# A two-layer hybrid transformer: gated linear recurrence, then windowed attention

A Trainium2 kernel in Tile, and a series of changes to it. Each change is traced through the code, then its result is given.

The kernel keeps the residual stream of 512 prompt tokens and 8 sample tokens in `X` in SBUF and alternates a modulated RMS norm, a projection and a gated residual add. Projections run on TensorE as three matmuls per chunk over high and low F32R parts of the weights (`wsp`) and of the activations (`A`, `A2` or `u`). The first layer scans each head's gated recurrence by block doubling. The second computes K and V once, then attends over a 128-token window with sinks, and `sample_attention` handles the cached samples. Tiles come from pools with a fixed number of slots per tag; Tile orders engines by tracked reads and writes, and a slot passes on once all accessors of its tile are done.

## The inputs

The reference program's inputs, by name, type and shape:

~~~text
x_prompt: float32 [1, 512, 1024]
x_sample: float32 [8, 1, 1024]
c_prompt: float32 [1, 1024]
c_sample: float32 [8, 1024]
state_hgrn: float32 [1, 8, 8, 128, 128]
cache_k: float32 [8, 128, 4, 64]
cache_v: float32 [8, 128, 4, 64]
w_ada: float32 [2, 1024, 6144]
b_ada: float32 [2, 6144]
norm1_g: float32 [2, 1024]
norm2_g: float32 [2, 1024]
hg_w_in: float32 [1, 1024, 4096]
hg_w_out: float32 [1, 1024, 1024]
hg_lower_bounds: float32 [1, 1024]
hg_gn_g: float32 [1, 128]
kv_w_ada: float32 [1024, 2048]
kv_b_ada: float32 [2048]
kv_norm_g: float32 [1024]
w_kv: float32 [1024, 512]
k_norm_g: float32 [64]
w_q: float32 [1, 1024, 1024]
q_norm_g: float32 [1, 64]
sinks: float32 [1, 16]
w_o: float32 [1, 1024, 1024]
w_up: float32 [2, 1024, 4096]
w_down: float32 [2, 4096, 1024]
~~~

## The kernel

This version passes the check below.

~~~python
from contextlib import ExitStack
import concourse.bass as bass
import concourse.tile as tile
from concourse import mybir
from concourse.masks import make_identity
from concourse._compat import with_exitstack
F32 = mybir.dt.float32
F32R = mybir.dt.float32r
U32 = mybir.dt.uint32
AF = mybir.ActivationFunctionType
ALU = mybir.AluOpType
AX = mybir.AxisListType
P = 128
D = 1024
KT = D // P
L = 512
NS = 8
T = L + NS
HEADS = 8
NB = L // P
FF = 4096
NQ, NKV, HD = 16, 4, 64
GROUP = NQ // NKV
EPS = 1e-6
SCALE = 0.125
LEVELS = (1, 2, 4, 8, 16)
WB = 4
PRIO = 400
HALVES = ((0, 256), (256, 520))
SH1, SC1, G1, SH2, SC2, G2 = range(6)
KVSH, KVSC = 12, 13
def _ap(base, offset, dims):
    return bass.AP(base.tensor, base.offset + offset, [list(base.ap[0])] + [list(d) for d in dims])
@with_exitstack
def yoco_kernel(ctx: ExitStack, tc: tile.TileContext, I, O, dbg=None):
    nc = tc.nc
    pe, dve, act, pool, sp = nc.tensor, nc.vector, nc.scalar, nc.gpsimd, nc.sync
    def open_pool(stack, name, bufs=1, psum=False):
        if psum:
            return stack.enter_context(tc.tile_pool(name=name, bufs=bufs, space=bass.MemoryType.PSUM))
        return stack.enter_context(tc.tile_pool(name=name, bufs=bufs))
    cst = open_pool(ctx, "cst")
    wp = open_pool(ctx, "wp", 2)
    actp = open_pool(ctx, "actp")
    tmp = open_pool(ctx, "tmp", 4)
    adas = {}
    mmp = open_pool(ctx, "mmp", 4, psum=True)
    psp = open_pool(ctx, "psp", 4, psum=True)
    def ps():
        return psp.tile([P, 512], F32, name="ps")
    def mmt():
        return mmp.tile([P, 512], F32, name="mm")
    def dump(name, ap):
        if dbg is not None and name in dbg:
            sp.dma_start(out=dbg[name], in_=ap)
    ident = cst.tile([P, P], F32, name="ident")
    make_identity(nc, ident)
    ones = cst.tile([P, P], F32, name="ones")
    pool.memset(ones, 1.0)
    X = cst.tile([P, KT, T], F32, name="X")
    MOD = cst.tile([P, 14, KT, 9], F32, name="MOD")
    cT = cst.tile([P, KT, 32], F32, name="cT")
    BT = cst.tile([P, 112], F32, name="BT")
    GT = cst.tile([P, 49], F32, name="GT")
    lbt = cst.tile([P, 2, KT], F32, name="lbt")
    acc = cst.tile([P, 5 * P], F32, name="acc")
    pool.memset(acc[:, T:], 0.0)
    pool.memset(cT, 0.0)
    expo = cst.tile([P, 8], F32, name="expo")
    pool.memset(expo, -0.5)
    N1 = [GT[:, 8 * l:8 * l + 8] for l in range(2)]
    N2 = [GT[:, 16 + 8 * l:24 + 8 * l] for l in range(2)]
    KVN = GT[:, 32:40]
    GN = GT[:, 48:49]
    def bc(ap, axis, n):
        a = ap.unsqueeze(axis)
        s = list(a.shape)
        s[axis] = n
        return a.broadcast_to(s)
    def ada(vec, half):
        if vec < 12:
            src = I["w_ada"][vec // 6, :, (vec % 6) * D + half * 512:(vec % 6) * D + half * 512 + 512]
        else:
            src = I["kv_w_ada"][:, (vec - 12) * D + half * 512:(vec - 12) * D + half * 512 + 512]
        src = src.rearrange("(r k p) f -> r p k f", p=P, k=4)
        acc_ps = ps()
        for r in range(2):
            wt = adas["p"].tile([P, 4, 512], F32, name="adaw")
            sp.dma_start(out=wt, in_=src[r])
            for kk in range(4):
                pe.matmul(acc_ps[32 * kk:32 * kk + 32, :], cT[:, 4 * r + kk, :], wt[:, kk, :],
                          start=(r == 0), stop=(r == 1))
        sb = tmp.tile([P, 512], F32, name="adasb", bufs=1)
        act.copy(sb, acc_ps)
        tp = ps()
        for t in range(4):
            pe.transpose(out=tp[:, t * P:(t + 1) * P], in_=sb[:, t * P:(t + 1) * P], identity=ident)
        red = tmp.tile([P, 4, 9], F32, name="adared", bufs=1)
        dve.tensor_reduce(red, tp.rearrange("p (t g j) -> p t j g", t=4, g=4)[:, :, 0:9, :], axis=AX.X, op=ALU.add)
        ks = slice(half * 4, half * 4 + 4)
        b = BT[:, vec * 8 + half * 4:vec * 8 + half * 4 + 4]
        dst = MOD[:, vec, ks, :]
        dve.tensor_tensor(dst, red, bc(b, 2, 9), ALU.add)
        g = {SC1: N1[0], SC2: N2[0], 6 + SC1: N1[1], 6 + SC2: N2[1], KVSC: KVN}.get(vec)
        if g is not None:
            dve.scalar_tensor_tensor(dst, dst, 1.0, bc(g[:, ks], 2, 9), ALU.add, ALU.mult)
    def square_acc(j, h):
        a, b = HALVES[h]
        if j == 0:
            act.activation(acc[:, a:b], X[:, 0, a:b], AF.Square)
        else:
            sq = tmp.tile([P, 264], F32, name="sq", tag="t")
            act.activation(sq[:, 0:b - a], X[:, j, a:b], AF.Square)
            dve.tensor_tensor(acc[:, a:b], acc[:, a:b], sq[:, 0:b - a], ALU.add)
    def rstd_bcast(h):
        a, b = HALVES[h]
        t0, nt = ((0, 2), (2, 3))[h]
        pm = ps()
        for t in range(nt):
            pe.matmul(pm[:, t:t + 1], acc[:, (t0 + t) * P:(t0 + t + 1) * P], ones[:, 0:1], start=True, stop=True)
        rs = tmp.tile([P, 2, 3], F32, name="rs", bufs=2)
        dve.tensor_scalar(rs[:, 0, 0:nt], pm[:, 0:nt], 1.0 / D, EPS, ALU.mult, ALU.add)
        pool.tensor_tensor(rs[:, 1, 0:nt], rs[:, 0, 0:nt], expo[:, 0:nt], ALU.pow)
        dg = tmp.tile([P, 3, P], F32, name="dg", bufs=1)
        dve.tensor_tensor(dg[:, 0:nt], bc(ident, 1, nt), bc(rs[:, 1, 0:nt], 2, P), ALU.mult)
        rb = ps()
        pe.matmul(rb[:, 0:b - a], ones, dg.rearrange("p a b -> p (a b)")[:, 0:b - a], start=True, stop=True)
        return rb[:, 0:b - a]
    def split_into(dst_hi, dst_lo, src, lo_eng=None):
        act.copy(dst_hi, src)
        (lo_eng or dve).tensor_tensor(dst_lo, src, dst_hi.bitcast(F32), ALU.subtract)
    def modulate(A, rb, h, va, vb):
        a = HALVES[h][0]
        for j in range(KT):
            t = tmp.tile([P, 264], F32, name="h0", tag="t")[:, 0:256]
            dve.scalar_tensor_tensor(t, X[:, j, a:a + 256], MOD[:, va, j, 8:9], rb[:, 0:256], ALU.mult, ALU.mult)
            hi = A[:, 0, j, a:a + 256]
            act.activation(hi, t, AF.Identity, bias=MOD[:, vb, j, 8:9])
            dve.scalar_tensor_tensor(A[:, 1, j, a:a + 256], t, MOD[:, vb, j, 8:9], hi.bitcast(F32),
                                     ALU.add, ALU.subtract)
            if h and j == 0:
                hs = tmp.tile([P, KT, NS], F32, name="hs", bufs=1)
                dve.tensor_tensor(hs, X[:, :, L:T], MOD[:, va, :, 0:NS], ALU.mult)
                dve.tensor_tensor(hs, hs, bc(rb[:, 256:264], 1, KT), ALU.mult)
                dve.tensor_tensor(hs, hs, MOD[:, vb, :, 0:NS], ALU.add)
                split_into(A[:, 0, :, L:T], A[:, 1, :, L:T], hs)
    def new_A():
        return actp.tile([P, 2, KT, T], F32R, name="A")
    def load_w(src):
        nk, cols = src.shape[0] // P, src.shape[1]
        raw = wp.tile([P, 2048], F32, name="wraw")[:, 0:nk * cols].rearrange("p (k f) -> p k f", k=nk)
        sp.dma_start(out=raw, in_=src.rearrange("(k p) f -> p k f", p=P))
        return raw
    def split_w(raw, lo_eng=None):
        nk, cols = raw.shape[1], raw.shape[2]
        w = wp.tile([P, 2, 1024], F32R, name="wsp", bufs=WB)[:, :, 0:nk * cols]
        w = w.rearrange("p s (k f) -> p s k f", k=nk)
        split_into(w[:, 0], w[:, 1], raw, lo_eng)
        return w
    def mm_half(w, A, h, k0=0):
        a, b = HALVES[h]
        nk = w.shape[2]
        m = mmt()
        for k in range(nk):
            for wi, ai in ((0, 0), (0, 1), (1, 0)):
                pe.matmul(m[:, 0:b - a], w[:, wi, k, :], A[:, ai, k0 + k, a:b],
                          start=(k == 0 and wi == 0 and ai == 0), stop=(k == nk - 1 and wi == 1))
        return m[:, 0:b - a]
    def residual(m, j, h, vg):
        a = HALVES[h][0]
        xv = X[:, j, a:a + 256]
        dve.scalar_tensor_tensor(xv, m[:, 0:256], MOD[:, vg, j, 8:9], xv, ALU.mult, ALU.add)
        if h:
            t = tmp.tile([P, NS], F32, name="xst")
            dve.tensor_tensor(t, m[:, 256:264], MOD[:, vg, j, 0:NS], ALU.mult)
            dve.tensor_tensor(X[:, j, L:T], X[:, j, L:T], t, ALU.add)
    def project(wsrc, A, vg, k0=0, nk=KT, by_half=False, lo_eng=None, after=None):
        for hs in (((0,), (1,)) if by_half else ((0, 1),)):
            for s in range(4):
                raw = load_w(wsrc[k0 * P:(k0 + nk) * P, s * 256:(s + 1) * 256])
                for f in range(2):
                    w = split_w(raw[:, :, f * P:(f + 1) * P], lo_eng)
                    for h in hs:
                        residual(mm_half(w, A, h, k0), 2 * s + f, h, vg)
                        if after:
                            after(2 * s + f, h)
    def mlp(l, A, up, fill, after):
        U = {}
        def up_chunk(c):
            u = up.tile([P, 2, KT, T], F32R, name="u")
            for s in range(4):
                raw = load_w(I["w_up"][l, :, c * D + s * 256:c * D + (s + 1) * 256])
                for f in range(2):
                    w = split_w(raw[:, :, f * P:(f + 1) * P])
                    j = 2 * s + f
                    for h in range(2):
                        a, b = HALVES[h]
                        m = mm_half(w, A, h)
                        r = tmp.tile([P, 264], F32, name="rl", tag="t")[:, 0:b - a]
                        act.activation(r, m, AF.Relu)
                        dve.tensor_tensor(r, r, r, ALU.mult)
                        split_into(u[:, 0, j, a:b], u[:, 1, j, a:b], r)
                if fill:
                    ada(*fill.pop(0))
            U[c] = u
        def down_chunk(c):
            project(I["w_down"][l, c * D:(c + 1) * D, :], U.pop(c), 6 * l + G2, by_half=(c == 3 and l == 0),
                    after=after if c == 3 else None)
        up_chunk(0)
        for c in range(1, 4):
            up_chunk(c)
            down_chunk(c - 1)
        down_chunk(3)
    stA = ctx.enter_context(ExitStack())
    adas["p"] = open_pool(stA, "adaA", 1)
    with ExitStack() as st:
        sup = open_pool(st, "sup")
        keep = adas["p"]
        adas["p"] = open_pool(st, "adaS", 5)
        C = sup.tile([72, P], F32, name="C")
        sp.dma_start(out=C[0:64, :], in_=I["c_sample"].rearrange("j (k p) -> (j k) p", p=P))
        sp.dma_start(out=C[64:72, :], in_=I["c_prompt"].rearrange("j (k p) -> (j k) p", p=P))
        sig = sup.tile([72, P], F32, name="sig")
        act.activation(sig, C, AF.Sigmoid)
        dve.tensor_tensor(sig, sig, C, ALU.mult)
        p0 = ps()
        pe.transpose(out=p0[:, 0:72], in_=sig, identity=ident[0:72, 0:72])
        dve.tensor_copy(cT[:, :, 0:9], p0[:, 0:72].rearrange("p (j k) -> p k j", k=KT))
        BR = sup.tile([112, P], F32, name="BR")
        sp.dma_start(out=BR[0:96, :], in_=I["b_ada"].rearrange("l (r p) -> (l r) p", p=P))
        sp.dma_start(out=BR[96:112, :], in_=I["kv_b_ada"].rearrange("(r p) -> r p", p=P))
        GR = sup.tile([49, P], F32, name="GR")
        for r0, n in ((0, "norm1_g"), (16, "norm2_g"), (40, "hg_lower_bounds"), (48, "hg_gn_g")):
            src = I[n].rearrange("l (r p) -> (l r) p", p=P)
            sp.dma_start(out=GR[r0:r0 + src.shape[0], :], in_=src)
        sp.dma_start(out=GR[32:40, :], in_=I["kv_norm_g"].rearrange("(r p) -> r p", p=P))
        p1 = ps()
        pe.transpose(out=p1[:, 0:112], in_=BR, identity=ident[0:112, 0:112])
        pe.transpose(out=p1[:, 112:161], in_=GR, identity=ident[0:49, 0:49])
        dve.tensor_copy(BT, p1[:, 0:112])
        dve.tensor_copy(GT, p1[:, 112:161])
        for v in (SH1, SC1):
            ada(v, 0)
        xs = sup.tile([NS, D], F32, name="xs")
        sp.dma_start(out=xs, in_=I["x_sample"].rearrange("b t d -> (b t) d"))
        xt = sup.tile([P, NB, D], F32, name="xt")
        for n in range(NB):
            sp.dma_start(out=xt[:, n, :], in_=I["x_prompt"][0, n * P:(n + 1) * P, :])
        p2 = ps()
        for j in range(KT):
            pe.transpose(out=p2[:, j * NS:(j + 1) * NS], in_=xs[:, j * P:(j + 1) * P], identity=ident[0:NS, 0:NS])
        dve.tensor_copy(X[:, :, L:T], p2[:, 0:64].rearrange("p (j s) -> p j s", s=NS))
        for j in range(KT):
            pj = ps()
            for n in range(NB):
                pe.transpose(out=pj[:, n * P:(n + 1) * P], in_=xt[:, n, j * P:(j + 1) * P], identity=ident)
            dve.tensor_copy(X[:, j, 0:L], pj)
            for h in range(2):
                square_acc(j, h)
        for v in (SH1, SC1):
            ada(v, 1)
        lraw = GT[:, 40:48]
        lm = sup.tile([P, 4, KT], F32, name="lm")
        dve.tensor_copy(lm[:, 0], lraw)
        dve.tensor_tensor(lm[:, 1], lraw, lm[:, 0], ALU.subtract)
        act.activation(lm[:, 1], lm[:, 1], AF.Exp)
        dve.reciprocal(lm[:, 2], lm[:, 1])
        dve.tensor_tensor(lm[:, 3], lm[:, 1], lm[:, 2], ALU.mult)
        dve.tensor_tensor(lbt[:, 0], lm[:, 3], lm[:, 3], ALU.subtract)
        dve.tensor_scalar(lbt[:, 1], lbt[:, 0], -1.0, 1.0, ALU.mult, ALU.add)
        adas["p"] = keep
    A = new_A()
    for h in range(2):
        modulate(A, rstd_bcast(h), h, SC1, SH1)
    dump("X0", X)
    with ExitStack() as st:
        hg = open_pool(st, "hg")
        hg2 = open_pool(st, "hg2", 2)
        o32 = hg.tile([P, HEADS, T], F32, name="o32")
        masks = hg.tile([P, len(LEVELS), P], F32, name="masks")
        sp.dma_start(out=masks, in_=I["hg_masks"].rearrange("l s t -> s l t"))
        masks_u = masks.bitcast(U32)
        dlt = hg.tile([P, 10], F32, name="dlt")
        sp.dma_start(out=dlt, in_=I["hg_delta"])
        smps = [hg.tile([P, 3, 4, 32], F32, name=f"smp{i}") for i in range(2)]
        for t in smps:
            pool.memset(t, 0.0)
        fss = [hg.tile([P, 2, NS], F32, name=f"fs{i}") for i in range(2)]
        win = I["hg_w_in"][0]
        def proj(grp, head, act_A):
            w = split_w(load_w(win[:, grp * D + head * P:grp * D + (head + 1) * P]), pool)
            for h in range(2):
                yield HALVES[h], mm_half(w, act_A, h)
        def proj_head(hd):
            KQ = hg2.tile([P, 2, T], F32, name="KQ")
            E = hg2.tile([P, 2, T], F32, name="E")
            V = hg2.tile([P, T], F32, name="V")
            pool.memset(E[:, 0, 0:L], 1.0)
            for (a, b), m in proj(1, hd, A):
                with tc.high_priority(offset=PRIO):
                    s = hg2.tile([P, 264], F32, name="sg")[:, 0:b - a]
                    act.activation(s, m, AF.Sigmoid)
                    dve.tensor_scalar(E[:, 1, a:b], s, lbt[:, 1, hd:hd + 1], lbt[:, 0, hd:hd + 1], ALU.mult, ALU.add)
                    dve.tensor_scalar(KQ[:, 0, a:b], E[:, 1, a:b], -1.0, 1.0, ALU.mult, ALU.add)
            for (a, b), m in proj(0, hd, A):
                with tc.high_priority(offset=PRIO):
                    s = hg2.tile([P, 264], F32, name="sg")[:, 0:b - a]
                    act.activation(s, m, AF.Sigmoid)
                    dve.tensor_tensor(KQ[:, 1, a:b], m, s, ALU.mult)
            for (a, b), m in proj(2, hd, A):
                with tc.high_priority(offset=PRIO):
                    act.copy(V[:, a:b], m)
            i, smp, fs = hd % 2, smps[hd // 2 % 2], fss[hd // 2 % 2]
            pool.tensor_copy(smp[:, 0:2, i, 0:NS], KQ[:, :, L:T])
            pool.tensor_copy(smp[:, 2, i, 0:NS], V[:, L:T])
            pool.tensor_copy(fs[:, i, :], E[:, 1, L:T])
            return KQ, E, V
        def gram(lhs, rhs):
            g = ps()
            for c in range(NB):
                pe.matmul(g[:, c * P:(c + 1) * P], lhs[:, c * P:(c + 1) * P], rhs[:, c * P:(c + 1) * P],
                          start=True, stop=True)
            return g.rearrange("p (c t) -> p c t", c=NB)
        def scan_head(h, KQ, E, V):
            att = hg2.tile([P, NB, P], F32, name="att")
            vT = ps()
            for c in range(NB):
                pe.transpose(out=vT[:, c * P:(c + 1) * P], in_=V[:, c * P:(c + 1) * P], identity=ident)
            vts = hg2.tile([P, L], F32, name="vts", bufs=1)
            act.copy(vts, vT)
            g = gram(KQ[:, 0, :], KQ[:, 1, :])
            dve.tensor_tensor(att, g, bc(ident, 1, NB), ALU.mult)
            big = {}
            for li, m in enumerate((1, 2, 4, 8, 16, 32, 64)):
                nb = L // (2 * m)
                dims = [[2 * m, nb], [T + m, 2], [1, m]]
                QK = hg2.tile([P, L], F32, name="QK", bufs=3)
                dve.tensor_tensor(_ap(QK, 0, [[2 * m, nb], [m, 2], [1, m]]), _ap(KQ, 0, dims), _ap(E, 0, dims), ALU.mult)
                tot = _ap(E, T + 2 * m - 1, [[2 * m, nb], [-m, 2], [0, m]])
                dve.tensor_tensor(_ap(E, 0, dims), _ap(E, 0, dims), tot, ALU.mult)
                if m <= 16:
                    g = gram(QK, QK)
                    dve.copy_predicated(att, bc(masks_u[:, li, :], 1, NB), g)
                else:
                    big[m] = QK
            g = ps()
            for c in range(NB):
                q = big[64][:, c * P:(c + 1) * P]
                pe.matmul(g[0:64, c * 64:(c + 1) * 64], q[:, 0:64], q[:, 64:128], start=True, stop=True)
            for c in range(NB):
                for b in range(2):
                    q = big[32][:, c * P + 64 * b:c * P + 64 * b + 64]
                    pe.matmul(g[64 * b:64 * b + 32, 256 + c * 32:256 + (c + 1) * 32], q[:, 0:32], q[:, 32:64],
                              start=True, stop=True)
            act.copy(att[0:64, :, 64:128], g[0:64, 0:256].rearrange("p (c t) -> p c t", c=NB))
            for b in range(2):
                act.copy(att[64 * b:64 * b + 32, :, 64 * b + 32:64 * b + 64],
                         g[64 * b:64 * b + 32, 256:384].rearrange("p (c t) -> p c t", c=NB))
            dve.tensor_tensor(KQ[:, :, 0:L], KQ[:, :, 0:L], E[:, :, 0:L], ALU.mult)
            kT = ps()
            for c in range(NB):
                pe.transpose(out=kT[:, c * P:(c + 1) * P], in_=KQ[:, 0, c * P:(c + 1) * P], identity=ident)
            kts = hg2.tile([P, L], F32, name="kts", bufs=1)
            act.copy(kts, kT)
            kv = ps()
            for c in range(NB):
                pe.matmul(kv[:, c * P:(c + 1) * P], kts[:, c * P:(c + 1) * P], vts[:, c * P:(c + 1) * P],
                          start=True, stop=True)
            S = hg2.tile([P, NB, P], F32, name="S", bufs=1)
            act.copy(S[:, 0], kv[:, 0:P])
            for c in range(1, NB):
                dve.scalar_tensor_tensor(S[:, c], S[:, c - 1], E[:, 1, c * P + P - 1:c * P + P], kv[:, c * P:(c + 1) * P],
                                         ALU.mult, ALU.add)
            sp.dma_start(out=O["hg_p"][0, 0, h], in_=S[:, NB - 1])
            po = ps()
            for c in range(NB):
                cs = slice(c * P, (c + 1) * P)
                pe.matmul(po[:, cs], att[:, c, :], vts[:, cs], start=True, stop=(c == 0))
                if c:
                    pe.matmul(po[:, cs], KQ[:, 1, cs], S[:, c - 1], start=False, stop=True)
            sq = hg2.tile([P, NB, P], F32, name="osq", bufs=1)
            act.activation(sq, po.rearrange("p (c v) -> p c v", c=NB), AF.Square)
            ms = hg2.tile([P, NB], F32, name="oms")
            dve.tensor_reduce(ms, sq, axis=AX.X, op=ALU.add)
            dve.tensor_scalar(ms, ms, 1.0 / P, EPS, ALU.mult, ALU.add)
            pool.tensor_tensor(ms, ms, expo[:, 0:NB], ALU.pow)
            dve.tensor_tensor(sq, po.rearrange("p (c v) -> p c v", c=NB), bc(ms, 2, P), ALU.mult)
            pt = ps()
            for c in range(NB):
                pe.transpose(out=pt[:, c * P:(c + 1) * P], in_=sq[:, c, :], identity=ident)
            act.activation(o32[:, h, 0:L], pt, AF.Copy, scale=GN)
        def sample_pair(p):
            smp, fs = smps[p % 2], fss[p % 2]
            S = hg.tile([P, 2, NS, P], F32, name="Ss")
            for i in range(2):
                sp.dma_start(out=S[:, i], in_=I["state_hgrn"][0, :, 2 * p + i].rearrange("b d v -> d b v"))
            tp = ps()
            pe.transpose(out=tp[:, 0:P], in_=smp[:, 0].rearrange("p a b -> p (a b)"), identity=ident)
            pe.transpose(out=tp[:, P:2 * P], in_=smp[:, 2].rearrange("p a b -> p (a b)"), identity=ident)
            kT = hg2.tile([P, 2, P], F32, name="skT", bufs=1)
            dve.tensor_tensor(kT, bc(tp[:, 0:P], 1, 2), bc(dlt[:, 8:10], 2, P), ALU.mult)
            vx = hg2.tile([P, NS, P], F32, name="vx", bufs=1)
            dve.tensor_tensor(vx, bc(tp[:, P:2 * P], 1, NS), bc(dlt[:, 0:8], 2, P), ALU.mult)
            for i in range(2):
                pool.tensor_tensor(S[:, i], S[:, i], bc(fs[:, i], 2, P), ALU.mult)
                for b in range(2):
                    kv = ps()
                    pe.matmul(kv, kT[:, i, :], vx[:, 4 * b:4 * b + 4, :], start=True, stop=True)
                    sv = S[:, i, 4 * b:4 * b + 4, :]
                    dve.tensor_tensor(sv, sv, kv.rearrange("p (b v) -> p b v", b=4), ALU.add)
                sp.dma_start(out=O["hg_s"][0, :, 2 * p + i].rearrange("b d v -> d b v"), in_=S[:, i])
            oo = hg2.tile([P, NS, P], F32, name="vx", bufs=1)[0:64]
            for b in range(2):
                po = ps()
                for i in range(2):
                    pe.matmul(po[32 * i:32 * i + 32, :], smp[:, 1, i, :], S[:, i, 4 * b:4 * b + 4, :], start=True, stop=True)
                dve.tensor_tensor(oo[:, 4 * b:4 * b + 4, :], po[0:64, :].rearrange("p (b v) -> p b v", b=4),
                                  bc(dlt[0:64, 4 * b:4 * b + 4], 2, P), ALU.mult)
            od = hg2.tile([64, P], F32, name="od", bufs=1)
            dve.tensor_reduce(od, oo.rearrange("p b v -> p v b"), axis=AX.X, op=ALU.add)
            sq = hg2.tile([64, P], F32, name="odq", bufs=1)
            ms = hg2.tile([64, 1], F32, name="odm")
            act.activation(sq, od, AF.Square, accum_out=ms)
            dve.tensor_scalar(ms, ms, 1.0 / P, EPS, ALU.mult, ALU.add)
            pool.tensor_tensor(ms, ms, expo[0:64, 0:1], ALU.pow)
            dve.tensor_scalar(od, od, ms, None, ALU.mult)
            pt = ps()
            pe.transpose(out=pt[:, 0:64], in_=od, identity=ident[0:64, 0:64])
            act.activation(o32[:, 2 * p:2 * p + 2, L:T], pt[:, 0:64].rearrange("p (i r) -> p i r", i=2)[:, :, 0:NS],
                           AF.Copy, scale=GN)
        fillA = [(v, h) for v in (G1, SH2, SC2) for h in range(2)]
        for hd in range(HEADS):
            c = proj_head(hd)
            scan_head(hd, *c)
            if hd % 2:
                sample_pair(hd // 2)
            if hd > 1:
                ada(*fillA.pop(0))
        dump("o32", o32)
        for hd in range(HEADS):
            for (a, b), m in proj(3, hd, A):
                s = hg2.tile([P, 264], F32, name="sg")[:, 0:b - a]
                act.activation(s, m, AF.Sigmoid)
                dve.tensor_tensor(s, m, s, ALU.mult)
                pool.tensor_tensor(o32[:, hd, a:b], o32[:, hd, a:b], s, ALU.mult)
        A = new_A()
        for j in range(HEADS):
            split_into(A[:, 0, j, :], A[:, 1, j, :], o32[:, j, :])
        project(I["hg_w_out"][0], A, G1, by_half=True, after=square_acc)
    stA.close()
    dump("X1", X)
    with ExitStack() as st:
        up = open_pool(st, "up0", 2)
        adas["p"] = open_pool(st, "adaB", 2)
        A = new_A()
        for h in range(2):
            modulate(A, rstd_bcast(h), h, SC2, SH2)
        fill = [(v, h) for v in (G2, KVSC, KVSH, 6 + SC1, 6 + SH1, 6 + G1, 6 + SC2, 6 + SH2) for h in range(2)]
        mlp(0, A, up, fill, square_acc)
        for h in range(2):
            ada(6 + G2, h)
    dump("X2", X)
    with ExitStack() as st:
        at = open_pool(st, "at")
        at2 = open_pool(st, "at2", 2)
        A = new_A()
        A2 = at.tile([P, 2, KT, T], F32R, name="A2")
        for h in range(2):
            rb = rstd_bcast(h)
            modulate(A, rb, h, KVSC, KVSH)
            modulate(A2, rb, h, 6 + SC1, 6 + SH1)
        rope = at.tile([P, 2, 2, 5, HD], F32, name="rope")
        sp.dma_start(out=rope[:, 0], in_=I["rope"].rearrange("c (n p) d -> p c n d", p=P))
        amask = at.tile([P, 3, P], F32, name="amask")
        sp.dma_start(out=amask, in_=I["att_masks"].rearrange("c s t -> s c t"))
        gkq = at.tile([P, 2, HD], F32, name="gkq")
        sp.dma_start(out=gkq[:, 0], in_=I["k_norm_g"].partition_broadcast(P))
        sp.dma_start(out=gkq[:, 1], in_=I["q_norm_g"][0].partition_broadcast(P))
        snk = at.tile([P, NQ], F32, name="snk")
        sp.dma_start(out=snk, in_=I["sinks"][0].partition_broadcast(P))
        H2 = HD // 2
        for c in (1, 0):
            g = gkq[:, c]
            pool.tensor_tensor(rope[:, c, 0], rope[:, 0, 0], bc(g, 1, 5), ALU.mult)
            for z in range(2):
                pool.tensor_tensor(rope[:, c, 1, :, z * H2:(z + 1) * H2], rope[:, 0, 1, :, z * H2:(z + 1) * H2],
                                   bc(g[:, (1 - z) * H2:(2 - z) * H2], 1, 5), ALU.mult)
        def head_rms(src, nr, tag):
            s3 = src.rearrange("p (h d) -> p h d", d=HD)
            sq = at2.tile([P, 256], F32, name="hsq")
            sqv = sq[0:nr].rearrange("p (h d) -> p h d", d=HD)
            act.activation(sqv, s3, AF.Square)
            ms = at2.tile([P, 4], F32, name=tag, bufs=4)
            m = ms[0:nr]
            dve.tensor_reduce(m, sqv, axis=AX.X, op=ALU.add)
            dve.tensor_scalar(m, m, 1.0 / HD, EPS, ALU.mult, ALU.add)
            pool.tensor_tensor(m, m, expo[0:nr, 0:4], ALU.pow)
            return m
        def rotate(src, nr, which, n, dst):
            s3 = src.rearrange("p (h d) -> p h d", d=HD)
            sw = at2.tile([P, 256], F32, name="hsw")[0:nr]
            dve.tensor_tensor(sw.rearrange("p (h c d) -> p h c d", c=2, d=H2),
                              _ap(src, H2, [[HD, 4], [-H2, 2], [1, H2]]),
                              bc(rope[0:nr, which, 1, n].rearrange("p (c d) -> p c d", c=2), 1, 4), ALU.mult)
            dve.tensor_tensor(dst, s3, bc(rope[0:nr, which, 0, n], 1, 4), ALU.mult)
            pool.tensor_tensor(dst, dst, sw.rearrange("p (h d) -> p h d", d=HD), ALU.add)
        def load_tok_w(src):
            raw = load_w(src)
            return [split_w(raw[:, 4 * q:4 * q + 4]) for q in range(2)]
        def tok_proj(A, w, n):
            nr = P if n < NB else NS
            cs = slice(n * P, n * P + nr)
            m = ps()
            for k in range(KT):
                for ai, wi in ((0, 0), (0, 1), (1, 0)):
                    pe.matmul(m[0:nr, 0:256], A[:, ai, k, cs], w[k // 4][:, wi, k % 4, :],
                              start=(k == 0 and ai == 0 and wi == 0), stop=(k == KT - 1 and ai == 1))
            return m[0:nr, 0:256]
        Kt = at.tile([P, 5, NKV, HD], F32, name="Kt")
        Vt = at.tile([P, 5, NKV, HD], F32, name="Vt")
        for half in range(2):
            w = load_tok_w(I["w_kv"][:, half * 256:(half + 1) * 256])
            for n in range(5):
                nr = P if n < NB else NS
                m = tok_proj(A, w, n)
                if half:
                    act.copy(Vt[0:nr, n], m.rearrange("p (h d) -> p h d", d=HD))
                else:
                    rs = head_rms(m, nr, "krs")
                    rotate(m, nr, 0, n, Kt[0:nr, n])
                    pool.tensor_tensor(Kt[0:nr, n], Kt[0:nr, n], bc(rs, 2, HD), ALU.mult)
        sp.dma_start(out=O["k_p"][0], in_=Kt[:, 3])
        sp.dma_start(out=O["v_p"][0], in_=Vt[:, 3])
        dump("Kt", Kt)
        dump("Vt", Vt)
        A = new_A()
        kz = at.tile([P, 2, 2, L], F32R, name="kz")
        pool.memset(kz.bitcast(F32), 0.0)
        def keys(kvh):
            tp = ps()
            for n in range(NB):
                kd = at2.tile([P, 2, HD], F32, name="kd")
                pool.tensor_copy(kd, bc(Kt[:, n, kvh], 1, 2))
                pe.transpose(out=tp[:, n * P:(n + 1) * P], in_=kd.rearrange("p a d -> p (a d)"), identity=ident)
            for e in range(2):
                r = slice(64 * e, 64 * e + 64)
                split_into(kz[r, 0, e], kz[r, 1, e], tp[r, :])
        def attend(kvh, n, m):
            rs = head_rms(m, P, "qrs")
            qt = at2.tile([P, GROUP, HD], F32, name="qt")
            rotate(m, P, 1, n, qt)
            tp = ps()
            for hp in range(2):
                pe.transpose(out=tp[:, hp * P:(hp + 1) * P], in_=qt[:, 2 * hp:2 * hp + 2].rearrange("p a d -> p (a d)"),
                             identity=ident)
            qT = at2.tile([P, 2, 256], F32R, name="qT")
            split_into(qT[:, 0], qT[:, 1], tp[:, 0:256])
            sc = at2.tile([P, GROUP, P], F32, name="sc")
            k0 = max(0, n - 1) * P
            wd = (n + 1) * P - k0
            for hp in range(2):
                gv = mmt()[:, 0:2 * wd].rearrange("p (e t) -> p e t", e=2)
                for i, (qi, ki) in enumerate(((0, 0), (0, 1), (1, 0))):
                    pe.matmul(gv, qT[:, qi, hp * P:(hp + 1) * P], kz[:, ki, :, k0:k0 + wd],
                              start=(i == 0), stop=(i == 2))
                sv = sc[:, 2 * hp:2 * hp + 2, :]
                if n:
                    act.copy(sv, gv[:, :, P:2 * P])
                    dve.copy_predicated(sv, bc(amask[:, 0].bitcast(U32), 1, 2), gv[:, :, 0:P])
                else:
                    dve.tensor_tensor(sv, gv, bc(amask[:, 2], 1, 2), ALU.add)
            hs = slice(GROUP * kvh, GROUP * (kvh + 1))
            mx = at2.tile([P, 5, GROUP], F32, name="mx", bufs=3)
            dve.tensor_scalar(mx[:, 4], rs, SCALE, None, ALU.mult)
            dve.reduce_max(mx[:, 0], sc, axis=AX.X)
            dve.tensor_tensor(mx[:, 0], mx[:, 0], mx[:, 4], ALU.mult)
            dve.tensor_tensor(mx[:, 0], mx[:, 0], snk[:, hs], ALU.max)
            dve.tensor_scalar(mx[:, 1], mx[:, 0], -1.0, None, ALU.mult)
            dve.tensor_tensor(mx[:, 2], snk[:, hs], mx[:, 0], ALU.subtract)
            act.activation(mx[:, 2], mx[:, 2], AF.Exp)
            for h in range(GROUP):
                act.activation(sc[:, h], sc[:, h], AF.Exp, scale=mx[:, 4, h:h + 1], bias=mx[:, 1, h:h + 1],
                               accum_out=mx[:, 3, h:h + 1])
            dve.tensor_tensor(mx[:, 3], mx[:, 3], mx[:, 2], ALU.add)
            dve.reciprocal(mx[:, 3], mx[:, 3])
            pool.tensor_tensor(sc, sc, bc(mx[:, 3], 2, P), ALU.mult)
            pt = ps()
            for h in range(GROUP):
                pe.transpose(out=pt[:, h * P:(h + 1) * P], in_=sc[:, h], identity=ident)
            ptv = pt.rearrange("p (h t) -> p h t", h=GROUP)
            pc = at2.tile([P, 2, GROUP, P], F32, name="pc")
            dve.tensor_tensor(pc[:, 1], ptv, bc(amask[:, 1], 1, GROUP), ALU.mult)
            if n:
                dve.tensor_tensor(pc[:, 0], ptv, pc[:, 1], ALU.subtract)
            po = ps()
            for e in range(2):
                for b in ((0, 1) if n else (1,)):
                    pe.matmul(po[64 * e:64 * e + 64, 0:256], Vt[:, n - 1 + b, kvh, :], pc[:, b, e::2, :],
                              start=(b == 0 or n == 0), stop=(b == 1))
            pov = po[:, 0:256].rearrange("p (g t) -> p g t", g=2)
            ts = slice(n * P, (n + 1) * P)
            split_into(A[:, 0, 2 * kvh:2 * kvh + 2, ts], A[:, 1, 2 * kvh:2 * kvh + 2, ts], pov)
        qz = at.tile([P, NS, 32], F32, name="qz")
        pool.memset(qz, 0.0)
        snks = at.tile([P, 2], F32, name="snks")
        pool.memset(snks, 0.0)
        for b4 in range(4):
            sp.dma_start(out=snks[32 * b4:32 * b4 + 8, :], in_=I["sinks"][0].rearrange("(v r) -> r v", r=8))
        def sample_attention(kvp):
            hs = slice(2 * kvp, 2 * kvp + 2)
            def window(cache, new, out):
                dst = at.tile([P, NS, P], F32, name="win")
                sp.dma_start(out=dst[0:P - 1].rearrange("p b (h d) -> p b h d", h=2),
                             in_=I[cache].rearrange("b j h d -> j b h d")[1:P, :, hs])
                sp.dma_start(out=dst[P - 1:P], in_=new[0:NS, 4, hs].rearrange("p h d -> p (h d)"))
                sp.dma_start(out=O[out].rearrange("b j h d -> j b h d")[:, :, hs],
                             in_=dst.rearrange("p b (h d) -> p b h d", h=2))
                return dst
            Ks = window("cache_k", Kt, "k_s")
            tp = ps()
            for g in range(GROUP):
                pe.transpose(out=tp[:, g * NS:(g + 1) * NS], in_=qs[:, g].rearrange("p c d -> p (c d)"),
                             identity=ident[0:NS, 0:NS])
            for c in range(2):
                r = slice(64 * c, 64 * c + 64)
                act.copy(qz[r, :, 4 * c:4 * c + 4], tp[r, 0:32].rearrange("p (g b) -> p b g", b=NS))
            sc = at2.tile([P, 4, P], F32, name="sc")[:, 0:2]
            g = ps()
            for bq in range(2):
                kT = ps()
                for b4 in range(4):
                    pe.transpose(out=kT[:, b4 * P:(b4 + 1) * P], in_=Ks[:, 4 * bq + b4, :], identity=ident)
                kTs = at2.tile([P, 4, P], F32, name="sc")
                act.copy(kTs, kT.rearrange("p (b t) -> p b t", b=4))
                for b4 in range(4):
                    pe.matmul(g[32 * b4:32 * b4 + 32, bq * P:(bq + 1) * P], qz[:, 4 * bq + b4, :], kTs[:, b4, :],
                              start=True, stop=True)
            act.copy(sc, g[:, 0:2 * P].rearrange("p (s t) -> p s t", s=2))
            mx = at2.tile([P, 4, 2], F32, name="smx")
            sk = snks[:, kvp:kvp + 1].broadcast_to([P, 2])
            dve.reduce_max(mx[:, 0], sc, axis=AX.X)
            dve.scalar_tensor_tensor(mx[:, 0], mx[:, 0], SCALE, sk, ALU.mult, ALU.max)
            dve.tensor_scalar(mx[:, 1], mx[:, 0], -1.0, None, ALU.mult)
            dve.tensor_tensor(mx[:, 2], sk, mx[:, 0], ALU.subtract)
            act.activation(mx[:, 2], mx[:, 2], AF.Exp)
            for h in range(2):
                act.activation(sc[:, h], sc[:, h], AF.Exp, scale=SCALE, bias=mx[:, 1, h:h + 1],
                               accum_out=mx[:, 3, h:h + 1])
            dve.tensor_tensor(mx[:, 3], mx[:, 3], mx[:, 2], ALU.add)
            dve.reciprocal(mx[:, 3], mx[:, 3])
            dve.tensor_tensor(sc, sc, bc(mx[:, 3], 2, P), ALU.mult)
            pt = ps()
            for h in range(2):
                pe.transpose(out=pt[:, h * P:(h + 1) * P], in_=sc[:, h], identity=ident)
            Vs = window("cache_v", Vt, "v_s")
            pts = at2.tile([P, 4, P], F32, name="sc")[:, 0:2]
            act.copy(pts, pt[:, 0:2 * P].rearrange("p (s t) -> p s t", s=2))
            po = ps()
            pov = po[:, 0:32].rearrange("p (f b) -> p f b", b=NS)
            for b in range(NS):
                for c in range(2):
                    col = 32 * (b % 4) + 4 * c
                    for e in range(2):
                        pe.matmul(pov[64 * e:64 * e + 64, 2 * c:2 * c + 2, b], Vs[:, b, c * HD:(c + 1) * HD],
                                  pts[:, b // 4, col + e:col + 4:2], start=True, stop=True)
            fs = slice(4 * kvp, 4 * kvp + 4)
            split_into(A[:, 0, fs, L:T], A[:, 1, fs, L:T], pov)
        for kvh in range(NKV):
            keys(kvh)
            w = load_tok_w(I["w_q"][0, :, kvh * 256:(kvh + 1) * 256])
            m = tok_proj(A2, w, 4)
            rs = head_rms(m, NS, "qrs")
            t = at2.tile([P, GROUP, HD], F32, name="qt")[0:NS]
            rotate(m, NS, 1, 4, t)
            if kvh % 2 == 0:
                qs = at.tile([NS, GROUP, 2, HD], F32, name="qs")
            pool.tensor_tensor(qs[:, :, kvh % 2, :], t, bc(rs, 2, HD), ALU.mult)
            for n in range(NB):
                attend(kvh, n, tok_proj(A2, w, n))
            if kvh % 2:
                sample_attention(kvh // 2)
        project(I["w_o"][0], A, 6 + G1, 0, 6)
        project(I["w_o"][0], A, 6 + G1, 6, 2, by_half=True, after=square_acc)
    dump("X3", X)
    with ExitStack() as st:
        up = open_pool(st, "up1", 2)
        yp = open_pool(st, "yp", 2)
        A = new_A()
        for h in range(2):
            modulate(A, rstd_bcast(h), h, 6 + SC2, 6 + SH2)
        ypr = O["y_p"][0].rearrange("(n p) d -> p n d", p=P)
        ysr = O["y_s"].rearrange("b t d -> (b t) d")
        def store(j, h):
            t = ps()
            y = yp.tile([P, 2, P], F32, name="y")
            for n in range(2):
                pe.transpose(out=t[:, n * P:(n + 1) * P], in_=X[:, j, (2 * h + n) * P:(2 * h + n + 1) * P], identity=ident)
            act.copy(y, t[:, 0:256].rearrange("p (n f) -> p n f", n=2))
            sp.dma_start(out=ypr[:, 2 * h:2 * h + 2, j * P:(j + 1) * P], in_=y)
            if h:
                pe.transpose(out=t[0:NS, 256:384], in_=X[:, j, L:T], identity=ident)
                ys = yp.tile([NS, P], F32, name="ys")
                act.copy(ys, t[0:NS, 256:384])
                sp.dma_start(out=ysr[:, j * P:(j + 1) * P], in_=ys)
        mlp(1, A, up, [], store)
_INS = ['x_prompt', 'x_sample', 'c_prompt', 'c_sample', 'state_hgrn', 'cache_k', 'cache_v',
        'w_ada', 'b_ada', 'norm1_g', 'norm2_g', 'hg_w_in', 'hg_w_out', 'hg_lower_bounds', 'hg_gn_g',
        'kv_w_ada', 'kv_b_ada', 'kv_norm_g', 'w_kv', 'k_norm_g', 'w_q', 'q_norm_g', 'sinks', 'w_o',
        'w_up', 'w_down']
_OUTS = [('y_p', (1, 512, 1024)), ('y_s', (8, 1, 1024)), ('hg_p', (1, 1, 8, 128, 128)),
         ('k_p', (1, 128, 4, 64)), ('v_p', (1, 128, 4, 64)), ('hg_s', (1, 8, 8, 128, 128)),
         ('k_s', (8, 128, 4, 64)), ('v_s', (8, 128, 4, 64))]
def _constants():
    import numpy as np
    f = np.float32
    i = np.arange(P)
    masks = np.stack([(i[:, None] // (2 * m) == i[None, :] // (2 * m)) & (i[:, None] % (2 * m) < m)
                      & (i[None, :] % (2 * m) >= m) for m in LEVELS]).astype(f)
    delta = np.zeros((P, 10), f)
    for r in range(P):
        if r % 32 < 8:
            delta[r, r % 32] = 1.0
            if r < 64:
                delta[r, 8 + r // 32] = 1.0
    half = HD // 2
    inv = f(10000.0) ** (-np.arange(half, dtype=f) / f(half))
    pos = np.concatenate([np.arange(L), np.full(P, 1024)]).astype(f)
    ang = pos[:, None] * inv[None, :]
    cos, sin = np.cos(ang), np.sin(ang)
    rope = np.stack([np.concatenate([cos, cos], 1), np.concatenate([-sin, sin], 1)]).astype(f)
    prev = (i[None, :] > i[:, None]).astype(f)
    cur = (i[:, None] <= i[None, :]).astype(f)
    neg = np.where(i[None, :] <= i[:, None], f(0), f(-1e30)).astype(f)
    return {"hg_masks": masks, "hg_delta": delta, "rope": rope, "att_masks": np.stack([prev, cur, neg])}
def kernel(**inputs):
    import numpy as _np
    import concourse.bacc as _bacc
    import concourse.tile as _tile
    from concourse import mybir as _mybir
    from concourse.bass_utils import run_bass_kernel_spmd as _run
    nc = _bacc.Bacc("TRN2", target_bir_lowering=False, num_devices=1)
    arrays, I, O = {}, {}, {}
    data = {n: _np.ascontiguousarray(inputs[n]) for n in _INS}
    data.update(_constants())
    for name, a in data.items():
        arrays[f"in_{name}_dram"] = a
        I[name] = nc.dram_tensor(f"in_{name}_dram", a.shape, _mybir.dt.from_np(a.dtype), kind="ExternalInput").ap()
    for name, shape in _OUTS:
        O[name] = nc.dram_tensor(f"out_{name}_dram", shape, F32, kind="ExternalOutput").ap()
    with _tile.TileContext(nc) as tc:
        yoco_kernel(tc, I, O)
    r = _run(nc, [arrays], core_ids=[0])
    return tuple(r.results[0][f"out_{name}_dram"] for name, _ in _OUTS)
~~~

## The check

Each version is built for the chip and then run in the instruction-level simulator with its race detector on. The run must end, and the outputs must be finite and agree with the reference within bounds. A version can fail by a data race (a PSUM bank conflict among them), a semaphore race, a deadlock, NaN or inf, wrong values, a read of memory that it has not written, or a refusal by the build. The simulator fills memory that was never written with NaN and refuses most reads of bytes that still belong to an earlier tile. Tile gives a tile its slot at its first write; tiles of one tag take their slots in the order in which the code first writes them, while other ready work may be reordered; a deadlock over slots is found when the kernel is built.

## Change 1, to the kernel above

~~~diff
--- before.py
+++ after.py
@@ -487,7 +487,7 @@
                                    bc(g[:, (1 - z) * H2:(2 - z) * H2], 1, 5), ALU.mult)
         def head_rms(src, nr, tag):
             s3 = src.rearrange("p (h d) -> p h d", d=HD)
-            sq = at2.tile([P, 256], F32, name="hsq")
+            sq = at2.tile([P, 256], F32, name="hsq", bufs=1)
             sqv = sq[0:nr].rearrange("p (h d) -> p h d", d=HD)
             act.activation(sqv, s3, AF.Square)
             ms = at2.tile([P, 4], F32, name=tag, bufs=4)
@@ -498,7 +498,7 @@
             return m
         def rotate(src, nr, which, n, dst):
             s3 = src.rearrange("p (h d) -> p h d", d=HD)
-            sw = at2.tile([P, 256], F32, name="hsw")[0:nr]
+            sw = at2.tile([P, 256], F32, name="hsw", bufs=1)[0:nr]
             dve.tensor_tensor(sw.rearrange("p (h c d) -> p h c d", c=2, d=H2),
                               _ap(src, H2, [[HD, 4], [-H2, 2], [1, H2]]),
                               bc(rope[0:nr, which, 1, n].rearrange("p (c d) -> p c d", c=2), 1, 4), ALU.mult)
@@ -534,21 +534,27 @@
         dump("Kt", Kt)
         dump("Vt", Vt)
         A = new_A()
-        kz = at.tile([P, 2, 2, L], F32R, name="kz")
-        pool.memset(kz.bitcast(F32), 0.0)
+        kzs = [at.tile([P, 2, 2, L], F32R, name=f"kz{i}") for i in range(2)]
+        for kz in kzs:
+            pool.memset(kz.bitcast(F32), 0.0)
         def keys(kvh):
+            kz = kzs[kvh % 2]
             tp = ps()
             for n in range(NB):
-                kd = at2.tile([P, 2, HD], F32, name="kd")
+                kd = at2.tile([P, 2, HD], F32, name="kd", bufs=1)
                 pool.tensor_copy(kd, bc(Kt[:, n, kvh], 1, 2))
                 pe.transpose(out=tp[:, n * P:(n + 1) * P], in_=kd.rearrange("p a d -> p (a d)"), identity=ident)
             for e in range(2):
                 r = slice(64 * e, 64 * e + 64)
                 split_into(kz[r, 0, e], kz[r, 1, e], tp[r, :])
-        def attend(kvh, n, m):
+        def queries(kvh, n, w):
+            m = tok_proj(A2, w, n)
             rs = head_rms(m, P, "qrs")
             qt = at2.tile([P, GROUP, HD], F32, name="qt")
             rotate(m, P, 1, n, qt)
+            return rs, qt
+        def scores(kvh, n, rs, qt):
+            kz = kzs[kvh % 2]
             tp = ps()
             for hp in range(2):
                 pe.transpose(out=tp[:, hp * P:(hp + 1) * P], in_=qt[:, 2 * hp:2 * hp + 2].rearrange("p a d -> p (a d)"),
@@ -584,6 +590,8 @@
             dve.tensor_tensor(mx[:, 3], mx[:, 3], mx[:, 2], ALU.add)
             dve.reciprocal(mx[:, 3], mx[:, 3])
             pool.tensor_tensor(sc, sc, bc(mx[:, 3], 2, P), ALU.mult)
+            return sc
+        def values(kvh, n, sc):
             pt = ps()
             for h in range(GROUP):
                 pe.transpose(out=pt[:, h * P:(h + 1) * P], in_=sc[:, h], identity=ident)
@@ -606,7 +614,7 @@
         pool.memset(snks, 0.0)
         for b4 in range(4):
             sp.dma_start(out=snks[32 * b4:32 * b4 + 8, :], in_=I["sinks"][0].rearrange("(v r) -> r v", r=8))
-        def sample_attention(kvp):
+        def sample_attention(kvp, qs):
             hs = slice(2 * kvp, 2 * kvp + 2)
             def window(cache, new, out):
                 dst = at.tile([P, NS, P], F32, name="win")
@@ -665,20 +673,31 @@
                                   pts[:, b // 4, col + e:col + 4:2], start=True, stop=True)
             fs = slice(4 * kvp, 4 * kvp + 4)
             split_into(A[:, 0, fs, L:T], A[:, 1, fs, L:T], pov)
-        for kvh in range(NKV):
-            keys(kvh)
-            w = load_tok_w(I["w_q"][0, :, kvh * 256:(kvh + 1) * 256])
+        def sample_queries(kvh, w, qs):
             m = tok_proj(A2, w, 4)
             rs = head_rms(m, NS, "qrs")
             t = at2.tile([P, GROUP, HD], F32, name="qt")[0:NS]
             rotate(m, NS, 1, 4, t)
-            if kvh % 2 == 0:
-                qs = at.tile([NS, GROUP, 2, HD], F32, name="qs")
             pool.tensor_tensor(qs[:, :, kvh % 2, :], t, bc(rs, 2, HD), ALU.mult)
-            for n in range(NB):
-                attend(kvh, n, tok_proj(A2, w, n))
-            if kvh % 2:
-                sample_attention(kvh // 2)
+        steps = [(kvh, n) for kvh in range(NKV) for n in range(NB)]
+        q, p = {}, {}
+        for i in range(len(steps) + 2):
+            if i < len(steps):
+                kvh, n = steps[i]
+                if n == 0:
+                    w = load_tok_w(I["w_q"][0, :, kvh * 256:(kvh + 1) * 256])
+                    keys(kvh)
+                    if kvh % 2 == 0:
+                        qs = at.tile([NS, GROUP, 2, HD], F32, name="qs")
+                q[i] = queries(kvh, n, w)
+                if n == NB - 1:
+                    sample_queries(kvh, w, qs)
+            if 1 <= i <= len(steps):
+                p[i - 1] = scores(*steps[i - 1], *q.pop(i - 1))
+            if i >= 2:
+                values(*steps[i - 2], p.pop(i - 2))
+            if i < len(steps) and n == NB - 1 and kvh % 2:
+                sample_attention(kvh // 2, qs)
         project(I["w_o"][0], A, 6 + G1, 0, 6)
         project(I["w_o"][0], A, 6 + G1, 6, 2, by_half=True, after=square_acc)
     dump("X3", X)
~~~

The change splits `attend` into `queries`, `scores` and `values` run as a three-stage pipeline over all steps, doubles `kz` by head parity, and gives `hsq`, `hsw` and `kd` one slot each. Two things are to be checked: whether the two `qt` slots suffice when `sample_queries` writes before the preceding `scores`, and whether the two `sc` slots serve `sample_attention` while an earlier `sc` awaits `values`.

When `n == NB - 1`, step `i` first writes `qt` in `queries`, then in `sample_queries`, while the tile of step `i - 1` is still to be read by `scores`. Three tiles want two slots, so the sample's `dve.tensor_tensor(dst, ...)` waits, holding `m` (one of four `ps` slots), `rs` and the only `hsw`. `scores` calls neither `rotate` nor `head_rms`. It needs slots of `ps`, `qT`, `mm`, `sc` and `mx`, and the tiles it displaces there have their last readers above it. Its two transposes of `qt` therefore run, and that slot passes to the sample.

At `i` = 7 and 15, `values` has read `sc` of step `i - 2`, and `sc` of step `i - 1` keeps one slot until the next trip. `sample_attention` first writes `kTs` twice, then `sc`, then `pts`. The last readers of the first three, matmuls into `g` or transposes into `pt`, stand above the next one's first write. All four go through the other slot one after another, and none waits for the pending `values`.

Verdict: it passes the check.

Result: the version passed the check.

## Change 2, on top of change 1

~~~diff
--- before.py
+++ after.py
@@ -41,7 +41,6 @@
         return stack.enter_context(tc.tile_pool(name=name, bufs=bufs))
     cst = open_pool(ctx, "cst")
     wp = open_pool(ctx, "wp", 2)
-    actp = open_pool(ctx, "actp")
     tmp = open_pool(ctx, "tmp", 4)
     adas = {}
     mmp = open_pool(ctx, "mmp", 4, psum=True)
@@ -58,6 +57,7 @@
     ones = cst.tile([P, P], F32, name="ones")
     pool.memset(ones, 1.0)
     X = cst.tile([P, KT, T], F32, name="X")
+    A = cst.tile([P, 2, KT, T], F32R, name="A")
     MOD = cst.tile([P, 14, KT, 9], F32, name="MOD")
     cT = cst.tile([P, KT, 32], F32, name="cT")
     BT = cst.tile([P, 112], F32, name="BT")
@@ -144,8 +144,8 @@
                 dve.tensor_tensor(hs, hs, bc(rb[:, 256:264], 1, KT), ALU.mult)
                 dve.tensor_tensor(hs, hs, MOD[:, vb, :, 0:NS], ALU.add)
                 split_into(A[:, 0, :, L:T], A[:, 1, :, L:T], hs)
-    def new_A():
-        return actp.tile([P, 2, KT, T], F32R, name="A")
+    def norm_modulate(h, va, vb):
+        modulate(A, rstd_bcast(h), h, va, vb)
     def load_w(src):
         nk, cols = src.shape[0] // P, src.shape[1]
         raw = wp.tile([P, 2048], F32, name="wraw")[:, 0:nk * cols].rearrange("p (k f) -> p k f", k=nk)
@@ -174,7 +174,7 @@
             t = tmp.tile([P, NS], F32, name="xst")
             dve.tensor_tensor(t, m[:, 256:264], MOD[:, vg, j, 0:NS], ALU.mult)
             dve.tensor_tensor(X[:, j, L:T], X[:, j, L:T], t, ALU.add)
-    def project(wsrc, A, vg, k0=0, nk=KT, by_half=False, lo_eng=None, after=None):
+    def project(wsrc, A, vg, k0=0, nk=KT, by_half=False, lo_eng=None, after=None, done=None):
         for hs in (((0,), (1,)) if by_half else ((0, 1),)):
             for s in range(4):
                 raw = load_w(wsrc[k0 * P:(k0 + nk) * P, s * 256:(s + 1) * 256])
@@ -184,7 +184,9 @@
                         residual(mm_half(w, A, h, k0), 2 * s + f, h, vg)
                         if after:
                             after(2 * s + f, h)
-    def mlp(l, A, up, fill, after):
+            if done:
+                done(hs[-1])
+    def mlp(l, up, fill, after, done=None):
         U = {}
         def up_chunk(c):
             u = up.tile([P, 2, KT, T], F32R, name="u")
@@ -200,12 +202,12 @@
                         act.activation(r, m, AF.Relu)
                         dve.tensor_tensor(r, r, r, ALU.mult)
                         split_into(u[:, 0, j, a:b], u[:, 1, j, a:b], r)
-                if fill:
+                for _ in range(-(-len(fill) // (16 - 4 * c - s))):
                     ada(*fill.pop(0))
             U[c] = u
         def down_chunk(c):
             project(I["w_down"][l, c * D:(c + 1) * D, :], U.pop(c), 6 * l + G2, by_half=(c == 3 and l == 0),
-                    after=after if c == 3 else None)
+                    after=after if c == 3 else None, done=done if c == 3 else None)
         up_chunk(0)
         for c in range(1, 4):
             up_chunk(c)
@@ -269,9 +271,8 @@
         dve.tensor_tensor(lbt[:, 0], lm[:, 3], lm[:, 3], ALU.subtract)
         dve.tensor_scalar(lbt[:, 1], lbt[:, 0], -1.0, 1.0, ALU.mult, ALU.add)
         adas["p"] = keep
-    A = new_A()
     for h in range(2):
-        modulate(A, rstd_bcast(h), h, SC1, SH1)
+        norm_modulate(h, SC1, SH1)
     dump("X0", X)
     with ExitStack() as st:
         hg = open_pool(st, "hg")
@@ -443,32 +444,27 @@
                 act.activation(s, m, AF.Sigmoid)
                 dve.tensor_tensor(s, m, s, ALU.mult)
                 pool.tensor_tensor(o32[:, hd, a:b], o32[:, hd, a:b], s, ALU.mult)
-        A = new_A()
         for j in range(HEADS):
             split_into(A[:, 0, j, :], A[:, 1, j, :], o32[:, j, :])
-        project(I["hg_w_out"][0], A, G1, by_half=True, after=square_acc)
+        project(I["hg_w_out"][0], A, G1, by_half=True, after=square_acc, done=lambda h: norm_modulate(h, SC2, SH2))
     stA.close()
     dump("X1", X)
+    rbs = acc[:, 0:T]
     with ExitStack() as st:
         up = open_pool(st, "up0", 2)
         adas["p"] = open_pool(st, "adaB", 2)
-        A = new_A()
-        for h in range(2):
-            modulate(A, rstd_bcast(h), h, SC2, SH2)
-        fill = [(v, h) for v in (G2, KVSC, KVSH, 6 + SC1, 6 + SH1, 6 + G1, 6 + SC2, 6 + SH2) for h in range(2)]
-        mlp(0, A, up, fill, square_acc)
-        for h in range(2):
-            ada(6 + G2, h)
+        fill = [(v, h) for v in (G2, KVSC, KVSH, 6 + SC1, 6 + SH1, 6 + G1, 6 + SC2, 6 + SH2, 6 + G2) for h in range(2)]
+        def kv_norm(h):
+            a, b = HALVES[h]
+            rb = rstd_bcast(h)
+            act.copy(rbs[:, a:b], rb)
+            modulate(A, rb, h, KVSC, KVSH)
+        mlp(0, up, fill, square_acc, kv_norm)
     dump("X2", X)
     with ExitStack() as st:
         at = open_pool(st, "at")
         at2 = open_pool(st, "at2", 2)
-        A = new_A()
         A2 = at.tile([P, 2, KT, T], F32R, name="A2")
-        for h in range(2):
-            rb = rstd_bcast(h)
-            modulate(A, rb, h, KVSC, KVSH)
-            modulate(A2, rb, h, 6 + SC1, 6 + SH1)
         rope = at.tile([P, 2, 2, 5, HD], F32, name="rope")
         sp.dma_start(out=rope[:, 0], in_=I["rope"].rearrange("c (n p) d -> p c n d", p=P))
         amask = at.tile([P, 3, P], F32, name="amask")
@@ -533,7 +529,8 @@
         sp.dma_start(out=O["v_p"][0], in_=Vt[:, 3])
         dump("Kt", Kt)
         dump("Vt", Vt)
-        A = new_A()
+        for h in range(2):
+            modulate(A2, rbs[:, HALVES[h][0]:HALVES[h][1]], h, 6 + SC1, 6 + SH1)
         kzs = [at.tile([P, 2, 2, L], F32R, name=f"kz{i}") for i in range(2)]
         for kz in kzs:
             pool.memset(kz.bitcast(F32), 0.0)
@@ -699,14 +696,12 @@
             if i < len(steps) and n == NB - 1 and kvh % 2:
                 sample_attention(kvh // 2, qs)
         project(I["w_o"][0], A, 6 + G1, 0, 6)
-        project(I["w_o"][0], A, 6 + G1, 6, 2, by_half=True, after=square_acc)
+        project(I["w_o"][0], A, 6 + G1, 6, 2, by_half=True, after=square_acc,
+                done=lambda h: norm_modulate(h, 6 + SC2, 6 + SH2))
     dump("X3", X)
     with ExitStack() as st:
         up = open_pool(st, "up1", 2)
         yp = open_pool(st, "yp", 2)
-        A = new_A()
-        for h in range(2):
-            modulate(A, rstd_bcast(h), h, 6 + SC2, 6 + SH2)
         ypr = O["y_p"][0].rearrange("(n p) d -> p n d", p=P)
         ysr = O["y_s"].rearrange("b t d -> (b t) d")
         def store(j, h):
@@ -721,7 +716,7 @@
                 ys = yp.tile([NS, P], F32, name="ys")
                 act.copy(ys, t[0:NS, 256:384])
                 sp.dma_start(out=ysr[:, j * P:(j + 1) * P], in_=ys)
-        mlp(1, A, up, [], store)
+        mlp(1, up, [], store)
 _INS = ['x_prompt', 'x_sample', 'c_prompt', 'c_sample', 'state_hgrn', 'cache_k', 'cache_v',
         'w_ada', 'b_ada', 'norm1_g', 'norm2_g', 'hg_w_in', 'hg_w_out', 'hg_lower_bounds', 'hg_gn_g',
         'kv_w_ada', 'kv_b_ada', 'kv_norm_g', 'w_kv', 'k_norm_g', 'w_q', 'q_norm_g', 'sinks', 'w_o',
~~~

The change keeps one `A` in `cst`, runs each next modulation from a `done` callback per half, spreads `fill` across `mlp`, and saves the norm broadcast in `acc` as `rbs` for `A2`. Two things are to be checked: whether `rbs` keeps its values in `acc` until `modulate` fills `A2`, and whether each `done` overwrites only columns of `A` that no later matmul of that projection needs.

`kv_norm` is the `done` of the last `down_chunk` of `mlp(0, ...)`, where `by_half` is true. For `h` = 0 the `pm` matmuls read `acc` columns 0 to 255, and `act.copy(rbs[:, a:b], rb)` depends on them through `rb`, so the sums are spent when the copy lands. `square_acc(j, 1)` then writes columns 256 to 519 only. `kv_norm(1)` reads 256 to 639 and overwrites 256 to 519, so the zeros above stay. The next writer of `acc` is `square_acc` in the last `w_o` projection, coded after both `A2` calls of `modulate` and ordered behind their reads.

For `hg_w_out`, all eight output chunks of half 0 read `A` columns 0 to 255 before `done(0)` rewrites them; half 1 reads 256 to 519. In `mlp`, `down_chunk(3)` multiplies `U`, and `up_chunk(3)`, the last reader of `A`, stands before it. For `w_o`, the first `project` reads chunks 0 to 5 in both halves without a `done`. The second reads chunks 6 and 7 by halves, each half finished before its `done`.

Verdict: it passes the check.

Result: the version passed the check.

## Change 3, on top of change 2

~~~diff
--- before.py
+++ after.py
@@ -449,7 +449,7 @@
         project(I["hg_w_out"][0], A, G1, by_half=True, after=square_acc, done=lambda h: norm_modulate(h, SC2, SH2))
     stA.close()
     dump("X1", X)
-    rbs = acc[:, 0:T]
+    rbs = cst.tile([P, T], F32, name="rbs")
     with ExitStack() as st:
         up = open_pool(st, "up0", 2)
         adas["p"] = open_pool(st, "adaB", 2)
~~~

The change gives `rbs` its own `[P, T]` F32 tile in `cst` in place of a view of `acc`. Two things are to be checked: whether the attention stage, with `cst`, `wp`, `tmp`, `at` and `at2` open together, still fits the usable SBUF of a partition, and whether `kv_norm` writes both halves of `rbs` before `modulate` reads them for `A2`.

`cst` is opened on `ctx` and stays open to the end, so `rbs` counts in every stage: 520 × 4 = 2,080 bytes. With `A` at 33,280, `X` at 16,640 and 9,380 for the rest, `cst` comes to 61,380 bytes per partition. `wp` takes 49,152 (two `wraw` and four `wsp` of 8,192) and `tmp` 8,384. `at` takes 74,312: `A2` 33,280, two `kz` tiles 16,384, the rest 24,648. These four sum to 193,228.

The Trainium skill's page "SBUF — State Buffer" gives about 208 KiB usable per partition, which leaves about 19,600. `at2` needs 21,424: `pc` 8,192, `qT` and `sc` 4,096 each, `qt` 2,048, the rest 2,992. That is about 1,800 bytes too many before any padding.

The data flow is in order. `kv_norm` runs for both halves and copies columns 0 to 255 and 256 to 519 before the `modulate` calls for `A2`. None of that is reached, because `at2` cannot be placed when the kernel is built.

Verdict: the build refuses it.

Result: the version was refused by the build.

~~~text
ValueError: Not enough space for pool "at2" with 21.09375 kb per partition, max_allocated=0 in MemoryType.SB. There was 19.0625 kb per partition left
  Pool allocated at kernel.py:41
  line 765, in kernel: yoco_kernel(tc, I, O)
~~~

## Change 4, on top of change 1

~~~diff
--- before.py
+++ after.py
@@ -498,7 +498,7 @@
             return m
         def rotate(src, nr, which, n, dst):
             s3 = src.rearrange("p (h d) -> p h d", d=HD)
-            sw = at2.tile([P, 256], F32, name="hsw", bufs=1)[0:nr]
+            sw = at2.tile([P, 256], F32, name="hsw")[0:nr]
             dve.tensor_tensor(sw.rearrange("p (h c d) -> p h c d", c=2, d=H2),
                               _ap(src, H2, [[HD, 4], [-H2, 2], [1, H2]]),
                               bc(rope[0:nr, which, 1, n].rearrange("p (c d) -> p c d", c=2), 1, 4), ALU.mult)
~~~

The change removes `bufs=1` from the `hsw` tile in `rotate`, so it takes the two slots that `at2` gives by default. Two things are to be checked: whether `at2`, with the second `hsw` slot, still fits the usable SBUF of a partition beside `cst`, `wp`, `actp`, `tmp` and `at`, and whether each `hsw` slot is rewritten only after its `pool.tensor_tensor` add.

In the attention stage six SBUF pools are open. Per partition, `cst` holds 26,020 bytes, `wp` 49,152, `actp` 33,280 and `tmp` 8,384. `at` holds 74,312, of which `A2` is 33,280 and the two `kz` tiles 16,384. The five sum to 191,148. The Trainium skill's page "SBUF — State Buffer" gives about 208 KiB usable, so about 21,700 bytes are left for `at2`.

One `hsw` slot is 256 × 4 = 1,024 bytes, and there are now two. With `hsq` 1,024, `kd` 512, `qt` 2,048, `qT` 4,096, `sc` 4,096, `pc` 8,192 and 432 for `krs`, `qrs`, `mx` and `smx`, `at2` needs 22,448 bytes. That exceeds the space by about 750 before any padding.

The order on `hsw` itself holds: a slot passes on only after all accessors of its tile, and the last is `pool.tensor_tensor(dst, dst, sw.rearrange("p (h d) -> p h d", d=HD), ALU.add)`. The build stops before any of this runs, since `at2` does not fit.

Verdict: the build refuses it.

Result: the version was refused by the build.

~~~text
ValueError: Not enough space for pool "at2" with 22.09375 kb per partition, max_allocated=0 in MemoryType.SB. There was 21.09375 kb per partition left
  Pool allocated at kernel.py:41
  line 770, in kernel: yoco_kernel(tc, I, O)
~~~

## Change 5, to the kernel above

~~~diff
--- before.py
+++ after.py
@@ -487,7 +487,7 @@
                                    bc(g[:, (1 - z) * H2:(2 - z) * H2], 1, 5), ALU.mult)
         def head_rms(src, nr, tag):
             s3 = src.rearrange("p (h d) -> p h d", d=HD)
-            sq = at2.tile([P, 256], F32, name="hsq")
+            sq = at2.tile([P, 256], F32, name="hsq", bufs=1)
             sqv = sq[0:nr].rearrange("p (h d) -> p h d", d=HD)
             act.activation(sqv, s3, AF.Square)
             ms = at2.tile([P, 4], F32, name=tag, bufs=4)
~~~

The change gives the `hsq` tile in `head_rms` one slot in place of the two that `at2` gives by default. Two things are to be checked: whether each `AF.Square` write to `hsq` waits for the previous call's `dve.tensor_reduce` to read it, and whether that slot is always freed without needing work that itself waits for a later `hsq`.

`head_rms` writes `hsq` once, in `act.activation(sqv, s3, AF.Square)`, and reads it once, in `dve.tensor_reduce(m, sqv, axis=AX.X, op=ALU.add)`. What it returns is `m`, a view of the separate `ms` tile. A slot is released only after every accessor of its tile, so the ScalarE write of one call waits for the VectorE reduction of the call before. The 25 calls, five for K and five for each of four `kvh`, take the slot in turn.

The reduction needs its `hsq`, already written, and a slot for `ms`; `krs` and `qrs` have four each. The tile it displaces is last read by the `Kt` product, the `qs` product or `dve.tensor_scalar(mx[:, 4], rs, SCALE, None, ALU.mult)`. All of these stand before the present call and rest on earlier `hsq` tiles only. The `Square` that waits holds a `ps` slot through its source, and the reduction writes no PSUM tile. Every wait points back in the code, so the slot always comes free.

Verdict: it passes the check.

Result: the version passed the check.

## Change 6, to the kernel above

~~~diff
--- before.py
+++ after.py
@@ -498,7 +498,7 @@
             return m
         def rotate(src, nr, which, n, dst):
             s3 = src.rearrange("p (h d) -> p h d", d=HD)
-            sw = at2.tile([P, 256], F32, name="hsw")[0:nr]
+            sw = at2.tile([P, 256], F32, name="hsw", bufs=1)[0:nr]
             dve.tensor_tensor(sw.rearrange("p (h c d) -> p h c d", c=2, d=H2),
                               _ap(src, H2, [[HD, 4], [-H2, 2], [1, H2]]),
                               bc(rope[0:nr, which, 1, n].rearrange("p (c d) -> p c d", c=2), 1, 4), ALU.mult)
~~~

The change gives the `hsw` tile in `rotate` one slot in place of the two that `at2` gives by default. Two things are to be checked: whether the next write of `sw` waits for the previous call's `pool.tensor_tensor` add to read it, and whether that add can always run, its `dst` slot in `qt` included, without work that waits for a later `hsw`.

`rotate` writes `sw` in its first `dve.tensor_tensor`, writes `dst` in the second, and reads both in `pool.tensor_tensor(dst, dst, sw.rearrange("p (h d) -> p h d", d=HD), ALU.add)`. That add is the last accessor of `sw`. With one slot, the next call's VectorE write takes the bytes only after the add on GpSimd has completed, because the release depends on every accessor.

The add needs `dst`. For K it is `Kt[0:nr, n]`, a tile of its own in `at`, with no slot to wait for. For queries it is one of two `qt` slots, and the tile displaced is that of two calls back. Its readers are the two transposes into `tp` in `attend`, or the product into `qs`. Both stand before the present call, and neither calls `rotate`. `tp` also precedes the present call's `m` among the `ps` tiles, so `m` cannot take a slot ahead of it. The new `qs` for `kvh` = 2 waits for `sample_attention(0)`, also earlier in the code. No wait needs a later `hsw`.

Verdict: it passes the check.

Result: the version passed the check.
